# A change to a kernel

A Trainium2 kernel in raw Bass. Each change is traced through the code before it is run; then its result is given, and at the end why.

## The inputs

From the reference program:

~~~python
D_MODEL = 2048
BATCH = 1
SEQ = 256
DEPTH = 2
CHUNK = 64
N_META = 16
N_MIXERS = 2
N_S5_LAYERS = (DEPTH + 1) // 2
N_ATT_LAYERS = DEPTH // 2
EPS = 1e-6
S5_WIDTH = D_MODEL // 2
S5_GROUP = 16
S5_GROUPS = S5_WIDTH // S5_GROUP
S5_STATE = 64
DT_MIN = 1e-3
DT_MAX = 1e-1
HEAD_DIM = 64
N_HEADS = D_MODEL // HEAD_DIM
N_KV = N_HEADS // 8
GQA = N_HEADS // N_KV
Q_WIDTH = N_HEADS * HEAD_DIM
KV_WIDTH = N_KV * HEAD_DIM
WINDOW = 128
WINDOW_CHUNKS = WINDOW // CHUNK
REL_BUCKETS = 32
REL_MAX_DIST = 128
D_FF = 4 * D_MODEL
kernel_name = "hybrid_s5_swa_sink_streaming_trunk"
~~~

The reference program's inputs, by name, type and shape:

~~~text
x: float32 [1, 256, 2048]
meta_tokens: float32 [16, 2048]
norm_mix_gain: float32 [2, 2048]
norm_mlp_gain: float32 [2, 2048]
s5_w_in: float32 [1, 2048, 1024]
s5_log_dt: float32 [1, 64]
s5_a_re: float32 [1, 64, 64]
s5_a_im: float32 [1, 64, 64]
s5_b_re: float32 [1, 64, 64, 16]
s5_b_im: float32 [1, 64, 64, 16]
s5_c_re: float32 [1, 64, 16, 64]
s5_c_im: float32 [1, 64, 16, 64]
s5_d: float32 [1, 1024]
s5_w_glu: float32 [1, 1024, 1024]
s5_b_glu: float32 [1, 1024]
s5_w_out: float32 [1, 1024, 2048]
attn_w_qkv: float32 [1, 2048, 2560]
attn_q_gain: float32 [1, 64]
attn_k_gain: float32 [1, 64]
attn_sinks: float32 [1, 32]
attn_w_o: float32 [1, 2048, 2048]
rel_bias_table: float32 [32, 32]
mlp_w1: float32 [2, 2048, 8192]
mlp_w2: float32 [2, 8192, 2048]
~~~

## The kernel

This version passes the check below. Parts that the changes do not touch are left out, as marked.

~~~python
import math
from contextlib import ExitStack
import numpy as np
import concourse.bass as bass
from concourse import mybir
F32, F32R, I32 = mybir.dt.float32, mybir.dt.float32r, mybir.dt.int32
ACT, ALU, AX = mybir.ActivationFunctionType, mybir.AluOpType, mybir.AxisListType
D, NMETA, SEQ = 2048, 16, 256
L = NMETA + SEQ
KT = D // 128
EPS = 1e-6
WIDTH, GROUPS, GCH, STATE = D // 2, 64, 16, 64
CT = WIDTH // 128
PAIRS = GROUPS // 2
CHUNKS = L // 2
HD, NH, NKV = 64, 32, 4
CHUNK, NC = 64, SEQ // 64
HEADS = NH // NKV
KEYS = 2 * CHUNK + NMETA
MH = NMETA // 2
WIN = slice(MH, MH + 2 * CHUNK)
BLOCK = CHUNK + NMETA
RING = 4
# ... lines 24 to 35 left out
W2_ORDER = [(0, 0), (0, 1), (1, 0), (1, 1), (0, 2), (0, 3), (1, 2), (1, 3)] + [(g, j) for g in (2, 3) for j in range(4)]
W2_BANK = [4, 6, 0, 2]
ENDS = ({7: 0, 15: 1, 19: 2, 23: 3, 27: 4, 31: 5},
        {7: 0, 15: 1, **{16 + k: 2 + g for k, (g, j) in enumerate(W2_ORDER) if j == 3}})
# ... lines 40 to 44 left out
V_GAIN, V_D, V_BGLU, V_QG, V_KG, NVEC = 0, 64, 72, 80, 81, 82
# ... lines 46 to 67 left out
def trunk(nc, x, meta, g_mix, g_mlp, w_in, log_dt, a_re, a_im, b_re, b_im, c_re, c_im, d_skip,
# ... lines 69 to 72 left out
    def sem(name):
        if name not in sems:
            sems[name] = ctx.enter_context(nc.semaphore(name))
        return sems[name]
# ... lines 77 to 85 left out
    META_ENDS = [[KEYS, 4], [MH + 2 * CHUNK, 2], [1, MH]]
# ... lines 87 to 94 left out
    with ctx:
        h = sb("h", [128, KT, L])
        raw = sb("raw", [128, RING, 2, 512])
# ... lines 98 to 107 left out
        acc = ctx.enter_context(nc.psum_tensor("acc", [128, 8, 512], F32))
# ... lines 109 to 112 left out
        whi = at(WS, "whi", [128, RING, 2, 512], F32R)
        wlo = at(WS + 16384, "wlo", [128, RING, 2, 512], F32R)
        hg_hi = at(HG, "hg_hi", [128, KT, L], F32R)
        hg_lo = at(HG + 17408, "hg_lo", [128, KT, L], F32R)
        a_hi = at(A0, "a_hi", [128, CT, L], F32R)
        a_lo = at(A0 + 8704, "a_lo", [128, CT, L], F32R)
# ... lines 119 to 126 left out
        g_hi, g_lo = gt[:, :, 0, :], gt[:, :, 1, :]
# ... lines 128 to 138 left out
        tb = at(AR + 29440, "tb", [128, 2, CHUNKS])
# ... lines 140 to 166 left out
        qn = at(AR + 38912, "qn", [128, 4, SEQ])
        kk = at(AR + 43008, "kk", [128, NKV, (NC + 1) * BLOCK + NMETA])
        qmean = at(AR + 49664, "qmean", [128, SEQ])
# ... lines 170 to 175 left out
        qsq = at(AR + 63552, "qsq", [128, 4, SEQ])
        o_sb = at(AR + 67648, "o_sb", [128, KT, SEQ])
        vpad = at(AR + 67648, "vpad", [128, 2, NMETA + CHUNK + SEQ])
# ... lines 179 to 185 left out
        o_hi = at(HG, "o_hi", [128, KT, SEQ], F32R)
        o_lo = at(HG + 17408, "o_lo", [128, KT, SEQ], F32R)
        hg3 = at(AR + 17408, "hg3", [128, 2, KT, L], F32R)
        hg3_hi, hg3_lo = hg3[:, 0, :, :], hg3[:, 1, :, :]
        gained = [(hg_hi, hg_lo)] * 3 + [(hg3_hi, hg3_lo)]
        def y_of(i):
            return acc[:, 6 + i % 2, 0:L].rearrange("p (r c) -> p r c", r=2)
        out_rows = at(HG, "out_rows", [128, 2, D])
        bias_dram = nc.dram_tensor("bias_by_distance", (NH, NREL), F32, kind="Internal").ap()
        s_raw = [sem(f"raw_landed{k}") for k in range(RING)]
        block = ctx.enter_context(nc.Block())
        def half(h0, i):
            return h0 if i is None else h0 + 32 * i
        def load_half(sp, h0, i, src):
            if h0 >= RING:
                sp.wait_ge(sem("lo_split"), half(h0 - RING + 1, i))
            else:
                sp.wait_ge(sem("in_used"), N_IN - RING + h0 + 1)
            sp.dma_start(raw[:, h0 % RING, :, :], src).then_inc(s_raw[h0 % RING], 16)
        def split_hi(act, h0, i=None):
            k = h0 % RING
            n = 16 * ((N_IN + h0) // RING + 1)
            act.wait_ge(s_raw[k], n if i is None else n + 16 * (32 // RING) * i)
            if h0 >= RING:
                act.wait_ge(sem("half_used"), half(h0 - RING + 1, i))
            nc.scalar.activation(whi[:, k, :, :], raw[:, k, :, :], ACT.Copy).then_inc(sem("hi_split"), 1)
        def split_lo(dve, h0, i=None):
            k = h0 % RING
            dve.wait_ge(sem("hi_split"), half(h0 + 1, i))
            nc.vector.tensor_tensor(wlo[:, k, :, :], raw[:, k, :, :], whi[:, k, :, :],
                                    ALU.subtract).then_inc(sem("lo_split"), 1)
        def mm_half(pe, h0, i, bset, xh, xl, kt, cols, first, last, packed=False, midway=None):
            pe.wait_ge(sem("lo_split"), half(h0 + 1, i))
            k, n_tok = h0 % RING, cols.stop - cols.start
            for t in range(2):
                if t == 1 and midway:
                    midway()
                for j, (w, xx) in enumerate(((whi, xh), (whi, xl), (wlo, xh))):
                    for n in range(4):
                        o = acc[:, bset + n // 2, SEQ * (n % 2):SEQ * (n % 2 + 1)] if packed \
                            else acc[:, 4 * bset + n, 0:n_tok]
                        m = nc.tensor.matmul(o, w[:, k, t, 128 * n:128 * n + 128], xx[:, kt + t, cols],
                                             start=first and t == 0 and j == 0 and not (packed and n % 2),
                                             stop=last and t == 1 and j == 2, skip_group_check=packed)
            m.then_inc(sem("half_used"), 1)
        ALLT, REAL = slice(0, L), slice(NMETA, L)
        def mm_group(pe, h0, i, g0, gi, xh, xl, halves, cols, ready=None):
            if g0 >= 2:
                pe.wait_ge(sem("group_out"), g0 - 1 if gi is None else g0 - 1 + 6 * gi)
            for j in range(halves):
                if ready:
                    ready(j)
                mm_half(pe, h0 + j, i, g0 % 2, xh, xl, 2 * j, cols, j == 0, j == halves - 1)
        def norm_act(act, k, g, cols, written):
            act.wait_ge(*written)
            for t in range(4 * g, 4 * g + 4):
                last = nc.scalar.activation(gained[k][0][:, t, cols], h[:, t, cols], ACT.Copy,
                                            scale=vecs[:, V_GAIN + 16 * k + t:V_GAIN + 16 * k + t + 1])
            last.then_inc(sem("hg_hi_ready"), 1)
# ... lines 245 to 248 left out
        def norm_dve(dve, k, g, cols):
            dve.wait_ge(sem("hg_hi_ready"), 4 * (k - 1) + g + 1)
            for t in range(4 * g, 4 * g + 4):
                last = nc.vector.scalar_tensor_tensor(
# ... lines 253 to 255 left out
            last.then_inc(sem("hg_ready"), 1)
# ... lines 257 to 262 left out
        def norm_pe(pe, k, bank, cols):
            n = cols.stop - cols.start
            pe.wait_ge(sem("ssq_ready"), 4 * k)
            nc.tensor.matmul(acc[:, bank, 0:n], ones, sq6[:, SSQ[3][2], cols], start=True,
# ... lines 267 to 278 left out
            dve.wait_ge(sem("stat_ready"), k + 1)
            nc.vector.tensor_scalar(var[:, cols], acc[:, STAT_BANK[k], 0:n], 1.0 / D, EPS, ALU.mult,
                                    ALU.add).then_inc(sem("var_ready"), 1)
        def norm_root_dve(dve, k, cols):
            dve.wait_ge(sem("rs0_ready"), k)
            link(nc.vector.tensor_copy(rstd[:, cols], rs0[:, cols]))
            newton(rstd[:, cols], var[:, cols], rs0[:, cols])
        def norm_rstd_dve(dve, k, cols):
            norm_var_dve(dve, k, cols)
            norm_root_dve(dve, k, cols)
        def norm_rstd_act(act, k, cols):
            act.wait_ge(sem("var_ready"), k)
            nc.scalar.activation(rs0[:, cols], var[:, cols], ACT.Ln).then_inc(sem("ln_ready"), 1)
            act.wait_ge(sem("ln_ready"), k)
            nc.scalar.activation(rs0[:, cols], rs0[:, cols], ACT.Exp, scale=-0.5).then_inc(sem("rs0_ready"), 1)
        STAT_BANK = [4, 4 * ((G_MLP0 + 1) % 2), 4 * ((G_QKV + 1) % 2), 4 * ((G_MLP1 + 1) % 2)]
        def mlp_pe(pe, H, G, layer, c, cols):
            h0, g0 = H + 32 * c, G + 6 * c
            atok = slice(0, cols.stop - cols.start)
            k = 1 + 2 * layer
            for g in range(2):
                def ready(j):
                    if c == 0 and g == 0 and j % 2 == 0:
                        pe.wait_ge(sem("hg_ready"), 4 * (k - 1) + j // 2 + 1)
                    if c == 0 and g == 0 and j == 6:
                        pe.wait_ge(sem("group_out"), g0)
                        norm_pe(pe, k, STAT_BANK[k], cols)
                if c == 0 and g == 1:
                    pe.wait_ge(sem("var_ready"), k)
                mm_group(pe, h0 + 8 * g, None, g0 + g, None, *gained[k], 8, cols, ready)
            for g in range(4):
                def ready(j):
                    if g == 0 and j % 2 == 0:
                        pe.wait_ge(sem("a_ready"), 16 * layer + 2 * c + j // 2 + 1)
                mm_group(pe, h0 + 16 + 4 * g, None, g0 + 2 + g, None, a_hi, a_lo, 4, atok, ready)
# ... lines 314 to 326 stand in the diff
            for g in range(2):
                def ready(j):
                    if c == 0 and g == 0 and j % 2 == 0:
                        pe.wait_ge(sem("hg_ready"), 8 + j // 2 + 1)
                    if c == 0 and g == 0 and j == 6:
                        pe.wait_ge(sem("group_out"), g0)
                        norm_pe(pe, 3, STAT_BANK[3], REAL)
                if c == 0 and g == 1:
                    pe.wait_ge(sem("var_ready"), 3)
                pe.wait_ge(sem("group_out"), g0 + (2 * g - 2 if c else g - 1))
# ... lines 337 to 343 stand in the diff
                if j == 0 and c == 0:
                    for tb in range(2):
                        for t in range(4):
                            nc.tensor.matmul(acc[:, bank + tb, 128 * t:128 * t + 128],
                                             h[:, 4 * g + t, NMETA + 128 * tb:NMETA + 128 * tb + 128], ident,
                                             start=t == 0, stop=False, is_transpose=True, skip_group_check=True)
                if g == 0 and j % 2 == 0:
                    pe.wait_ge(sem("a_ready"), 16 + 2 * c + j // 2 + 1)
# ... lines 352 to 364 stand in the diff
            k = 1 + 2 * layer
            def a_count(m):
                return 16 * layer + 2 * c + m if i is None else 16 * layer + m + 2 * i
            def low(g):
                dve.wait_ge(sem("a_hi_ready"), a_count(g + 1))
                nc.vector.tensor_tensor(a_lo[:, 4 * g:4 * g + 4, 0:n], asq[:, :, 0:n],
                                        a_hi[:, 4 * g:4 * g + 4, 0:n], ALU.subtract).then_inc(sem("a_ready"), 1)
            for j in range(32):
                ends = ENDS[layer].get(j)
# ... lines 374 to 380 stand in the diff
                            dve.wait_ge(sem("a_sq_ready"), a_count(ends))
                        if layer:
                            dve.wait_ge(sem("low_part"), a_count(ends) - 15)
                            nc.vector.tensor_tensor(rbuf[:, :, 0:n], rbuf[:, :, 0:n], src,
                                                    ALU.add).then_inc(sem("both_parts"), 1)
                            dve.wait_ge(sem("both_parts"), a_count(ends) - 15)
                            src = rbuf[:, :, 0:n]
                        nc.vector.scalar_tensor_tensor(
                            out=rbuf[:, :, 0:n], in0=src, scalar=0.0,
                            in1=view(rstd[:, cols], [[0, 4], [1, n]]),
                            op0=ALU.max, op1=ALU.mult).then_inc(sem("group_out"), 1)
                    else:
                        g = ends - 2
                        dve.wait_ge(sem("group_out"), g0 + ends - 5 if i is None else g0 + ends - 5 + 6 * i)
                        if layer:
                            src = acc[:, W2_BANK[g]:W2_BANK[g] + 2, :]
# ... lines 397 to 403 stand in the diff
                if h0 + j + RING < H_END:
                    split_lo(dve, h0 + j + RING, i)
                if ends in (0, 1):
                    low(ends)
                if last_chunk and ends is not None and ends >= 2 and layer == 0:
                    norm_dve(dve, 2, ends - 2, ALLT)
        def bias_load(eng, k):
            bd = bias_dram
            if k < 2:
                eng.dma_start(bias_w[64 * k:64 * k + 64, :, :],
                              bass.AP(bd.tensor, REL0 - 2 * CHUNK + 1,
                                      [[1, 64], [NREL, NH], [1, 128]])).then_inc(sem("bias_landed"), 16)
            else:
                pr, par = (k - 2) // 2, k % 2
                first = REL0 - NMETA - CHUNK * (2 * pr + par + 1) + 1
                eng.dma_start(bias_m[64 * par:64 * par + 64, pr, :, :],
                              bass.AP(bd.tensor, first, [[1, 64], [NREL, NH], [1, NMETA]])).then_inc(sem("bias_landed"), 16)
        def mlp_act(act, H, G, layer, c, i, cols, last_chunk):
            h0, g0 = (H + 32 * c, G + 6 * c) if i is None else (H, G)
            n = cols.stop - cols.start
            for j in range(32):
                ends = ENDS[layer].get(j)
                if ends == 0 and i is None and c == 0:
                    norm_rstd_act(act, 1 + 2 * layer, cols)
                if h0 + j + RING < H_END:
                    split_hi(act, h0 + j + RING, i)
                if layer == 0 and c == 0 and i is None and j in BIAS_AFTER:
                    if j == BIAS_AFTER[0]:
                        act.wait_ge(sem("bias_stored"), 16)
                        act.wait_ge(sem("g_ready"), CT)
                    bias_load(act, BIAS_AFTER.index(j))
                if ends in (0, 1):
                    cnt = 16 * layer + ends + (2 * c if i is None else 2 * i)
                    if layer:
                        low = 4 * ((g0 + ends) % 2)
                        act.wait_ge(sem("half_used"), half(h0 + j + 1, i))
# ... lines 440 to 442 left out
                    act.wait_ge(sem("group_out"), g0 + ends + 1 if i is None else g0 + ends + 1 + 6 * i)
                    if layer or c or ends or i is not None:
# ... lines 445 to 447 left out
                    nc.scalar.activation(a_hi[:, 4 * ends:4 * ends + 4, 0:n], asq[:, :, 0:n],
                                         ACT.Copy).then_inc(sem("a_hi_ready"), 1)
                if last_chunk and ends is not None and ends >= 2 and layer == 0:
                    norm_act(act, 2, ends - 2, ALLT, (sem("group_out"), g0 + ends + 1))
# ... lines 452 to 454 left out
        ANGLE_PART = [slice(0, 8), slice(8, PAIRS)]
        def P(k):
            return prm[:, k, :]
        def raw_in(k, cols=256):
# ... lines 459 to 463 left out
        def _(sp):
            sp.dma_start(prow[:, 0, :], a_re[0].rearrange("(q g) p -> q (g p)", g=2)).then_inc(sem("par_landed"), 16)
            sp.dma_start(prow[:, 1, :], a_im[0].rearrange("(q g) p -> q (g p)", g=2)).then_inc(sem("par_landed"), 16)
            sp.dma_start(dtrow[:, :], log_dt[0].rearrange("(q g) -> q g", g=2)).then_inc(sem("par_landed"), 16)
            def x_block(b):
                for tb in range(2):
                    sp.dma_start(xs[:, tb, 512 * b:512 * b + 512],
                                 x[0, 128 * tb:128 * tb + 128, 512 * b:512 * b + 512]).then_inc(sem(f"x_landed{b}"), 16)
            def in_weights(k):
                if k < RING:
                    src, dst = w_in[0][512 * k:512 * k + 512, 0:256], raw_in(k)
                else:
                    sp.wait_ge(sem("in_used"), k - RING + 1)
                    src = w_in[0][1024 * (k % 2):1024 * (k % 2) + 1024, 64 * (k - k % 2):64 * (k - k % 2) + 128]
                    dst = raw_in(k % RING, 128)
                sp.dma_start(dst, src.rearrange("(t p) n -> p t n", p=128)).then_inc(s_raw[k % RING], 16)
            sp.dma_start(ms[:, :], meta).then_inc(sem("ms_landed"), 16)
            x_block(0)
            in_weights(0)
            x_block(1)
            for part, b in enumerate((b_re, b_im)):
                sp.dma_start(braw[:, part, :], b[0].rearrange("(q g) p c -> q (g p c)", g=2)).then_inc(sem("b_landed"), 16)
            in_weights(1)
            sp.dma_start(ms2[:, :], bass.AP(meta.tensor, meta.offset,
                                            [[D // 8, 8], [D, NMETA], [1, D // 8]])).then_inc(sem("ms2_landed"), 16)
            x_block(2)
            in_weights(2)
            x_block(3)
            for k in range(3, N_IN):
                in_weights(k)
            def stream(h0, w, n_groups, halves, col0=0):
                for g in range(n_groups):
                    for j in range(halves):
                        src = w[256 * j:256 * j + 256, col0 + 512 * g:col0 + 512 * g + 512]
                        load_half(sp, h0 + halves * g + j, None, src.rearrange("(t p) n -> p t n", p=128))
            def stream_mlp(H, layer):
                with sp.Fori(0, 8) as c:
                    for g in range(2):
                        for j in range(8):
                            src = w1[layer, 256 * j:256 * j + 256, bass.ds(c * 1024 + 512 * g, 512)]
                            load_half(sp, H + 8 * g + j, c, src.rearrange("(t p) n -> p t n", p=128))
                    for k, (g, j) in enumerate(W2_ORDER if layer else [(g, j) for g in range(4) for j in range(4)]):
                        src = w2[layer, bass.ds(c * 1024 + 256 * j, 256), 512 * g:512 * g + 512]
                        load_half(sp, H + 16 + k, c, src.rearrange("(t p) n -> p t n", p=128))
            stream(H_GLU, w_glu[0], 2, 4)
            stream(H_OUT, w_out[0], 4, 4)
            stream_mlp(H_MLP0, 0)
            stream(H_QKV, w_qkv[0], 1, 8, D)
            stream(H_QKV + 8, w_qkv[0], 4, 8)
            for k, (g, j) in enumerate(WO_ORDER):
# ... lines 514 to 524 stand in the diff
            def warm_up(n):
                for _ in range(n):
                    nc.tensor.matmul(acc[:, 0, 0:128], warm[:, :], warm[:, :], start=True, stop=True)
            pe.wait_ge(sem("warm_ready"), 1)
            warm_up(4)
            pe.wait_ge(sem("ident_landed"), 16)
            pe.wait_ge(sem("dt_spread"), 1)
            for k in range(3):
                m = tr(acc[:, 6, PAIRS * k:PAIRS * (k + 1)], prow[:, k, :], ident[0:PAIRS, 0:PAIRS])
            m.then_inc(sem("par_tr"), 1)
            pe.wait_ge(sem("gain_landed"), 16)
            tr(acc[:, 7, 0:KT], vrow[0:KT, :], ident[0:KT, 0:KT]).then_inc(sem("gain_tr"), 1)
            def x_unit(n):
                if n == 0:
                    pe.wait_ge(sem("ms_landed"), 16)
                if n % 2 == 0:
                    pe.wait_ge(sem(f"x_landed{n // 2}"), 32)
                if n >= 2:
                    pe.wait_ge(sem("x_out"), n - 1)
                for t in range(2):
                    k, bank = 2 * n + t, 2 + 2 * (n % 2) + t
                    tr(acc[:, bank, 0:NMETA], ms[:, 128 * k:128 * k + 128], ident[0:NMETA, 0:NMETA])
                    for tb in range(2):
                        m = tr(acc[:, bank, NMETA + 128 * tb:NMETA + 128 * tb + 128],
                               xs[:, tb, 128 * k:128 * k + 128], ident)
                m.then_inc(sem("x_tr"), 1)
            def b_turn(part):
                pe.wait_ge(sem("b_landed"), 32)
                pe.wait_ge(sem("start_out"), part + 1)
                for c in range(GCH):
                    m = tr(acc[:, 6 + part, PAIRS * c:PAIRS * (c + 1)], braw[:, part, c::GCH],
                           ident[0:PAIRS, 0:PAIRS])
                m.then_inc(sem("b_tr"), 1)
            def c_turn(part):
                pe.wait_ge(sem(f"c_landed{part}"), 16 * 8)
                pe.wait_ge(sem("x_out"), 8)
# ... lines 561 to 571 left out
            def in_half(k):
# ... lines 573 to 579 left out
                pe.wait_ge(s_raw[k % RING], 16 * (k // RING + 1))
                for t in range(8):
                    m = nc.tensor.matmul(acc[:, IN_BANK[i], 0:L], raw_in(k % RING, 128)[:, t, :],
# ... lines 583 to 635 left out
            for tb in range(2):
                nc.tensor.matmul(acc[:, 4, NMETA + 128 * tb:NMETA + 128 * tb + 128], ones, dssq[:, tb, :],
                                 start=True, stop=True, skip_group_check=True)
            nc.tensor.matmul(acc[:, 4, 0:NMETA], ones[0:NMETA, :], dssq[0:NMETA, 2, 0:NMETA], start=True, stop=True,
                             skip_group_check=True).then_inc(sem("stat_ready"), 1)
# ... lines 641 to 643 left out
            def responses(power, tiles, last=False):
# ... lines 645 to 650 left out
                for i in tiles:
                    for part in range(2):
                        for q in range(4):
                            m = nc.tensor.matmul(acc[32 * q:32 * q + 32, power, GCH * i:GCH * i + GCH],
# ... lines 655 to 657 left out
                                                 skip_group_check=True)
                if power == 0 and tiles.stop == CT:
                    pe.wait_ge(sem("skip_ready"), 1)
                    nc.tensor.matmul(acc[:, 0, 0:128], ident, skip[:, :, :].rearrange("p i c -> p (i c)"),
                                     start=False, stop=True, skip_group_check=True)
                if last:
                    m.then_inc(sem("kd_tr"), 1)
            def s5_in(i):
# ... lines 666 to 670 left out
                for part in range(2):
                    for r in range(2):
                        for a in range(4):
                            rows = slice(32 * a, 32 * a + 32)
                            m = nc.tensor.matmul(acc[:, 2 + a, CHUNKS * part:CHUNKS * (part + 1)],
                                                 wb[rows, i, 1 - r, part, :], u[rows, i, r::2],
                                                 start=part == 0 and r == 0, stop=r == 1,
                                                 skip_group_check=True)
                m.then_inc(sem("v_ready"), 1)
            def s5_out(i):
                bank = 6 + i % 2
                if i == 0:
                    pe.wait_ge(sem("kd_ready"), 1)
                if i < 2:
                    pe.wait_ge(sem("u_out"), u_count(i + 2))
                if i >= 2:
                    pe.wait_ge(sem("gh_ready"), i - 1)
                for r, power, s in ((0, 0, 0), (1, 1, 0), (1, 0, 1)):
                    nc.tensor.matmul(acc[:, bank, CHUNKS * r:CHUNKS * (r + 1)], kd[:, power, i, :],
                                     u[:, i, s::2], start=r == 0, stop=False, skip_group_check=True)
                if i == 0:
                    pe.wait_ge(sem("ca_ready"), 2)
                pe.wait_ge(sem("zs_ready"), i + 1)
                for zz, parts in ((zs, (1, 0)), (zc, (0, 1))):
                    if zz is zc:
                        pe.wait_ge(*((sem("zc_ready"), i + 1) if i < CT - 1 else (sem("zc_last"), 1)))
                    for r, k in ((0, 0), (0, 1), (1, 0), (1, 1)):
                        part = parts[k]
                        for a in range(4):
                            m = nc.tensor.matmul(
                                acc[32 * a:32 * a + 32, bank, CHUNKS * r + 1:CHUNKS * (r + 1)],
                                ca[:, r, part, i, 32 * a:32 * a + 32], zz[i % 2][:, k, CHUNKS * a:CHUNKS * (a + 1) - 1],
                                start=False, stop=zz is zc and k == 1, skip_group_check=True)
                m.then_inc(sem("y_ready"), 1)
            def glu_part(j, n0):
                pe.wait_ge(sem("g_ready"), 2 * j + 2)
                pe.wait_ge(sem("lo_split"), H_GLU + j + 1)
# ... lines 708 to 716 stand in the diff
                    m.then_inc(sem("half_used"), 1)
            responses(0, range(3))
            s5_in(0)
            responses(0, range(3, CT))
            responses(1, range(CT), last=True)
            s5_in(1)
            in_half(6)
            in_half(7)
            beside = {1: (8,), 2: (9, 10), 3: (11, 12), 4: (13, 14), 5: (15,)}
            for i in range(1, CT - 2):
                s5_in(i + 1)
                s5_out(i - 1)
                for k in beside[i]:
                    in_half(k)
            s5_out(CT - 3)
            s5_in(CT - 1)
            glu_part(0, 0)
            glu_part(1, 0)
            s5_out(CT - 2)
            glu_part(0, 2)
            glu_part(1, 2)
            s5_out(CT - 1)
            for j in (2, 3):
                glu_part(j, 0)
                glu_part(j, 2)
            pe.wait_ge(sem("g_ready"), CT)
            mm_group(pe, H_GLU + 4, None, G_GLU + 1, None, g_hi, g_lo, 4, ALLT)
            for g in range(4):
                def ready(j):
                    if g == 0:
                        pe.wait_ge(sem("z_ready"), j + 1)
                mm_group(pe, H_OUT + 4 * g, None, G_OUT + g, None, a_hi, a_lo, 4, ALLT, ready)
            for c in range(8):
                mlp_pe(pe, H_MLP0, G_MLP0, 0, c, ALLT)
            def kv_stats():
                pe.wait_ge(sem("group_out"), G_QKV + 1)
# ... lines 753 to 762 left out
            def q_stat(n):
# ... lines 764 to 766 left out
                for t in range(4):
                    m = nc.tensor.matmul(acc[32 * t:32 * t + 32, 2, 0:SEQ], block64[:, 0::4], qsq[:, t, :],
                                         start=True, stop=True, skip_group_check=True)
                m.then_inc(sem("q_stat"), 1)
            def q_turn(n):
                pe.wait_ge(sem("q_mean"), n + 1)
                for pr in range(2):
                    m = tr(acc[:, 2, SEQ + 128 * pr:SEQ + 128 * pr + 128], qmean[:, 128 * pr:128 * pr + 128], ident)
                m.then_inc(sem("q_turned"), 1)
            def scores(s):
# ... lines 777 to 783 left out
                for t in range(4):
                    for par in range(2):
                        rows = slice(64 * par, 64 * par + 64)
                        bank, col = (4 + par, KEYS * t) if t < 3 else (6 + par, 2 * KEYS)
                        for cp in range(2):
                            c = 2 * pr + cp
                            keys = kk[rows, n, BLOCK * c:BLOCK * c + 2 * (BLOCK + MH)]
                            m = nc.tensor.matmul(
                                acc[64 * cp:64 * cp + 64, bank, col:col + KEYS].rearrange("p (b k) -> p b k", b=2),
                                qn[rows, t, CHUNK * c:CHUNK * c + CHUNK],
                                keys.rearrange("p (b k) -> p b k", b=2)[:, :, 0:KEYS // 2],
                                start=True, stop=True, skip_group_check=True)
# ... lines 796 to 810 left out
            def values(s):
# ... lines 812 to 815 left out
                halves = [slice(64 * par, 64 * par + 64) for par in range(2)]
                for cp in range(2):
                    for par in range(2):
                        o = acc[halves[par], 7, :].rearrange("p (t c q) -> p t c q", t=4, c=2)[:, :, cp, :]
                        nc.tensor.matmul(o, vw[:, 2 * pr + cp, n, :],
                                         ptw[:, par::2, CHUNK * cp:CHUNK * cp + CHUNK],
                                         start=cp == 0, stop=False, skip_group_check=True)
                for t in range(4):
                    for par in range(2):
                        m = nc.tensor.matmul(acc[halves[par], 7, 128 * t:128 * t + 128], vm[:, n, 2 * t + par, :],
                                             ptm[:, :], start=False, stop=True, skip_group_check=True)
# ... lines 827 to 841 left out
            for g in range(5):
# ... lines 843 to 846 left out
                if g == 1:
                    pe.wait_ge(sem("group_out"), G_QKV)
                if g >= 3:
                    pe.wait_ge(sem("group_out"), G_QKV + g)
                if g == 2:
                    pe.wait_ge(sem("kv_read"), 1)
                def ready(j):
                    if g == 0 and j % 2 == 0:
                        pe.wait_ge(sem("hg_ready"), 4 + j // 2 + 1)
                    if g == 0 and j == 6:
                        pe.wait_ge(sem("group_out"), G_QKV)
# ... lines 858 to 861 left out
                for j in range(8):
# ... lines 863 to 870 left out
                    mm_half(pe, H_QKV + 8 * g + j, None, 4 if g == 1 else 0, hg_hi, hg_lo, 2 * j, REAL, j == 0, j == 7, True,
# ... lines 872 to 874 left out
                    elif g >= 2:
                        attend(g - 2, j)
            values(5)
            for k, (g, j) in enumerate(WO_ORDER):
                if j == 0:
                    if g == 0:
                        pe.wait_ge(sem("group_out"), G_WO)
                    if g == 1:
                        pe.wait_ge(sem("s_read"), 8)
                    if g == 2:
                        pe.wait_ge(sem("group_out"), G_WO + 1)
                if k == 0:
                    pe.wait_ge(sem("o_first"), 1)
                elif g == 0 and (j == 1 or j % 2 == 0):
                    pe.wait_ge(sem("o_ready"), j // 2 + 1)
                mm_half(pe, H_WO + k, None, WO_BANK[g], o_hi, o_lo, 2 * j, slice(0, SEQ), j == 0, j == 7, True,
# ... lines 891 to 896 left out
        def _(act):
# ... lines 898 to 911 left out
            def turns(src, dst_half, dst_full, ready, done):
                act.wait_ge(sem(ready), 1)
                nc.scalar.activation(dst_full, src, ACT.Sin, scale=SIN_FULL)
                nc.scalar.activation(dst_half, src, ACT.Sin, scale=SIN_FULL / 2).then_inc(sem(done), 1)
            def spread(dst, src, ready, n, done):
                act.wait_ge(sem(ready), n)
                for g in range(2):
                    ps = slice(64 * g, 64 * g + 64)
                    op = nc.scalar.activation(dst[ps, :, :].rearrange("p k (q g c) -> p k q g c", g=2, c=GCH)[:, :, :, g, :],
                                              src[ps, :, :, :], ACT.Copy)
# ... lines 922 to 925 left out
            def squares(part):
                act.wait_ge(sem("sums_zero"), 1)
                for b in range(2):
                    cols = slice(1024 * part, 1024 * part + 1024)
# ... lines 930 to 1007 left out
            for i in range(CT):
# ... lines 1009 to 1014 left out
                nc.scalar.activation(tb[:, :, :], y_of(i), ACT.Square, scale=math.sqrt(0.044715)).then_inc(sem("ysq_ready"), 1)
                act.wait_ge(sem("t_made"), i + 1)
                nc.scalar.activation(thb[:, :, :], tb[:, :, :], ACT.Tanh, scale=math.sqrt(2 / math.pi)).then_inc(sem("th_ready"), 1)
# ... lines 1018 to 1022 left out
                nc.scalar.activation(view(g_hi[:, i, :], BY_CHUNK), ghb[:, :, :], ACT.Copy, scale=0.5).then_inc(sem("g_hi_ready"), 1)
# ... lines 1024 to 1026 left out
            for j in range(8):
                if j % 4 == 3:
                    g = j // 4
                    act.wait_ge(sem("half_used"), H_GLU + j + 1)
# ... lines 1031 to 1037 left out
                    for q in range(2):
                        act.wait_ge(*((sem("group_out"), G_GLU + g + 1) if q else (sem("gate_out"), g + 1)))
                        nc.scalar.activation(a_hi[:, 4 * g + 2 * q:4 * g + 2 * q + 2, :], rbuf[:, 2 * q:2 * q + 2, :], ACT.Copy,
                                             scale=0.5).then_inc(sem("z_hi_ready"), 1)
                split_hi(act, H_GLU + j + RING)
            for j in range(16):
                split_hi(act, H_OUT + j + RING)
                if j % 4 == 3:
                    norm_act(act, 1, j // 4, ALLT, (sem("group_out"), G_OUT + j // 4 + 1))
# ... lines 1047 to 1055 left out
            def q_squares(n):
                act.wait_ge(sem("group_out"), G_QKV + 2 + n)
                nc.scalar.activation(qsq[:, :, :], qn[:, :, :], ACT.Square).then_inc(sem("qsq_ready"), 1)
            def exps(s):
# ... lines 1060 to 1064 left out
                for half_ in range(2):
                    act.wait_ge(sem("max_ready"), 2 * s + half_ + 1)
                    hs = slice(4 * half_, 4 * half_ + 4)
# ... lines 1068 to 1078 left out
            def out_rows(s):
# ... lines 1080 to 1083 left out
            def out_hi(n):
                act.wait_ge(sem("o_out"), 2 * n + 2)
                if n == 0:
                    act.wait_ge(sem("half_used"), H_WO)
                    nc.scalar.activation(o_hi[:, 0:2, :], o_sb[:, 0:2, :], ACT.Copy).then_inc(sem("o_hi_first"), 1)
                rows = (slice(None), slice(4 * n if n else 2, 4 * n + 4))
                nc.scalar.activation(o_hi[rows], o_sb[rows], ACT.Copy).then_inc(sem("o_hi_ready"), 1)
            def attend(n, j):
# ... lines 1092 to 1096 left out
                if j == 6:
                    out_rows(2 * n)
                    turned(2 * n + 1)
            for j in range(40):
                if j == 6:
                    norm_rstd_act(act, 2, ALLT)
                if j % 8 == 0 and j >= 24:
                    out_rows(2 * (j // 8 - 3) + 1)
# ... lines 1105 to 1108 left out
                split_hi(act, H_QKV + j + RING)
                g = j // 8
                if j == 7:
                    act.wait_ge(sem("group_out"), G_QKV + 1)
# ... lines 1113 to 1120 left out
            out_rows(5)
            out_hi(2)
            for j in range(32):
                split_hi(act, H_WO + j + RING)
                if j < 8:
                    attend(3, j)
                if j == 8:
                    out_rows(7)
                    out_hi(3)
                if j in WO_ENDS:
                    norm_act(act, 3, WO_ENDS[j], REAL, (sem("group_out"), G_WO + WO_ENDS[j] + 1))
            mlp_act(act, H_MLP1, G_MLP1, 1, 0, None, REAL, False)
            with act.Fori(1, 7) as c:
                mlp_act(act, H_MLP1, G_MLP1, 1, None, c, REAL, False)
            mlp_act(act, H_MLP1, G_MLP1, 1, 7, None, REAL, True)
        @block.gpsimd
        def _(pool):
            tt = nc.gpsimd.tensor_tensor
            rows = [(V_GAIN + 16 * k, (g_mix, g_mlp)[k % 2][k // 2].rearrange("(a b) -> a b", b=128)) for k in (1, 2, 3)]
            rows += [(V_D, d_skip[0].rearrange("(a b) -> a b", b=128)),
                     (V_BGLU, b_glu[0].rearrange("(a b) -> a b", b=128))]
            for r0, src in rows:
                pool.dma_start(vrow[r0:r0 + src.shape[0], :], src).then_inc(sem("vec_landed"), 16)
# ... lines 1144 to 1149 left out
            for part, c in enumerate((c_re, c_im)):
                for t in range(4):
                    for g in range(2):
                        src = c[0].rearrange("(t q g) c p -> t g q c p", t=4, g=2)[t, g]
                        pool.dma_start(craw[:, part, t, 64 * g:64 * g + 64], src).then_inc(sem(f"c_landed{part}"), 16)
# ... lines 1155 to 1190 left out
        def _(dve):
# ... lines 1192 to 1197 left out
            for k, turn in enumerate((SIN_FULL / 2, 0.5, -SIN_FULL / 4)):
# ... lines 1199 to 1206 left out
            def exp_exact(dst, src):
                x_, k_, r_, q_ = P(T0), P(T1), P(T2), P(T3)
                link(ts(x_, src, -87.0, 88.0, ALU.max, ALU.min))
# ... lines 1210 to 1220 left out
                link(stt(out=dst, in0=q_, scalar=1.0, in1=P(T4), op0=ALU.add, op1=ALU.mult))
            def to_nearest(dst, src, magic=MAGIC):
                link(ts(dst, src, magic, magic, ALU.add, ALU.subtract))
# ... lines 1224 to 1320 left out
            def scale(dst, src, swapped, re, im, sign, done):
# ... lines 1322 to 1324 left out
                tt(dst[:, :, :, :], src, f_re, ALU.mult)
                link(tt(btmp[:, :, :, :], swapped, f_im, ALU.mult))
                tt(dst[:, :, :, :], dst[:, :, :, :], btmp[:, :, :, :], ALU.add).then_inc(sem(done), 1)
# ... lines 1328 to 1429 left out
            def s5_cubic(i):
                dve.wait_ge(sem("ysq_ready"), i + 1)
                stt(out=tb[:, :, :], in0=tb[:, :, :], scalar=1.0, in1=y_of(i), op0=ALU.add,
# ... lines 1433 to 1436 left out
            def s5_low(i):
                dve.wait_ge(sem("g_hi_ready"), i + 1)
                stt(out=view(g_lo[:, i, :], BY_CHUNK), in0=ghb[:, :, :], scalar=0.5, in1=view(g_hi[:, i, :], BY_CHUNK),
# ... lines 1440 to 1465 left out
            for j in range(8):
                if j % 4 == 3:
# ... lines 1468 to 1471 left out
                    link(tt(asq[:, :, :], g_hi[:, 4 * g:4 * g + 4, :], g_lo[:, 4 * g:4 * g + 4, :], ALU.add))
                    for q in range(2):
                        part = slice(2 * q, 2 * q + 2)
                        dve.wait_ge(sem("glu_tanh"), 2 * g + q + 1)
                        stt(out=rbuf[:, part, :], in0=rbuf[:, part, :], scalar=1.0, in1=asq[:, part, :],
                            op0=ALU.add, op1=ALU.mult).then_inc(sem("group_out") if q else sem("gate_out"), 1)
                    for q in range(2):
                        dve.wait_ge(sem("z_hi_ready"), 2 * g + q + 1)
                        tiles = slice(4 * g + 2 * q, 4 * g + 2 * q + 2)
                        stt(out=a_lo[:, tiles, :], in0=rbuf[:, 2 * q:2 * q + 2, :], scalar=0.5,
                            in1=a_hi[:, tiles, :], op0=ALU.mult, op1=ALU.subtract).then_inc(sem("z_ready"), 1)
                split_lo(dve, H_GLU + j + RING)
            def residual(G, g, cols):
                n = cols.stop - cols.start
                dst = h[:, 4 * g:4 * g + 4, cols]
                tt(dst, dst, acc[:, 4 * ((G + g) % 2):4 * ((G + g) % 2) + 4, 0:n], ALU.add).then_inc(sem("group_out"), 1)
            for j in range(16):
                if j % 4 == 3:
                    dve.wait_ge(sem("half_used"), H_OUT + j + 1)
                    residual(G_OUT, j // 4, ALLT)
                split_lo(dve, H_OUT + j + RING)
# ... lines 1493 to 1498 left out
            def q_mean(n):
                dve.wait_ge(sem("q_stat"), n + 1)
                ts(qmean[:, :], acc[:, 2, 0:SEQ], EPS, None, ALU.add).then_inc(sem("q_mean"), 1)
            def q_root(n):
                dve.wait_ge(sem("q_turned"), n + 1)
                var_q, root, t = small[:, 14:16, :], small[:, 12:14, :], small[:, 16:18, :]
                v.tensor_copy(var_q, acc[:, 2, SEQ:].rearrange("p (c h x) -> p c h x", c=2, h=HEADS)[:, :, :, 0]
# ... lines 1506 to 1523 left out
            def softmax_max(s, half_):
                n, pr, b = s // 2, s % 2, 6 * (s % 2)
                hs = slice(4 * half_, 4 * half_ + 4)
# ... lines 1527 to 1531 left out
                ends = view(p, META_ENDS)
                link(tt(ends, ends, bias_m[:, pr, first:first + 4, :].rearrange("p h (b k) -> p h b k", b=2), ALU.add))
# ... lines 1534 to 1540 left out
            def softmax_den(s, half_):
                b = 6 * (s % 2)
                hs = slice(4 * half_, 4 * half_ + 4)
# ... lines 1544 to 1554 left out
            def out_low(n):
# ... lines 1556 to 1559 left out
                rows = (slice(None), slice(4 * n if n else 2, 4 * n + 4))
                tt(o_lo[rows], o_sb[rows], o_hi[rows], ALU.subtract).then_inc(sem("o_ready"), 1)
# ... lines 1562 to 1586 left out
            for j in range(40):
# ... lines 1588 to 1590 left out
                if j % 8 == 7:
                    dve.wait_ge(sem("half_used"), H_QKV + j + 1)
                    b = 4 * ((G_QKV + g) % 2)
                    if g == 0:
                        tt(kvb[:, :, :], acc[:, b:b + 4, 0:L], view(rstd[:, :], [[0, 4], [1, L]]),
                           ALU.mult).then_inc(sem("group_out"), 1)
                        dve.wait_ge(sem("group_out"), G_QKV + 1)
# ... lines 1598 to 1602 left out
                    else:
# ... lines 1604 to 1606 left out
                        tt(qn[:, :, :].rearrange("p t (c q) -> p (t c) q", q=CHUNK)[:, :, ::-1],
                           acc[:, FIRST_Q:FIRST_Q + 2, :].rearrange("p b (c q) -> p (b c) q", q=CHUNK),
                           view(rstd[:, REAL], [[0, 4], [1, SEQ]]), ALU.mult).then_inc(sem("group_out"), 1)
# ... lines 1610 to 1619 left out
                split_lo(dve, H_QKV + j + RING)
# ... lines 1621 to 1632 left out
                if j in (11, 12, 13):
                    for n in ((0, 1), (2,), (3,))[j - 11]:
                        ps = slice(64 * (n % 2), 64 * (n % 2) + 64)
# ... lines 1636 to 1649 left out
            for j in range(32):
                if j in WO_ENDS:
                    g = WO_ENDS[j]
                    dve.wait_ge(sem("half_used"), H_WO + j + 1)
                    dst = h[:, 4 * g:4 * g + 4, REAL]
                    tt(dst, dst, acc[:, WO_BANK[g]:WO_BANK[g] + 2, :].rearrange("p b (t n) -> p (b t) n", t=2),
                       ALU.add).then_inc(sem("group_out"), 1)
# ... lines 1657 to 1662 left out
                split_lo(dve, H_WO + j + RING)
# ... lines 1664 to 1667 left out
                if j in WO_ENDS:
                    norm_dve(dve, 3, WO_ENDS[j], REAL)
            mlp_dve(dve, H_MLP1, G_MLP1, 1, 0, None, REAL, False)
            with dve.Fori(1, 7) as c:
                mlp_dve(dve, H_MLP1, G_MLP1, 1, None, c, REAL, False)
            mlp_dve(dve, H_MLP1, G_MLP1, 1, 7, None, REAL, True)
# ... lines 1674 to 1676 left out
def kernel(**inputs):
# ... lines 1678 to 1686 left out
    args.append(nc.dram_tensor("out", (1, SEQ, D), F32, kind="ExternalOutput").ap())
# ... lines 1688 to 1690 left out
~~~

## The check

Each version is built for the chip and then run in the instruction-level simulator with its race detector on. The run must end, and the outputs must be finite and agree with the reference within bounds. A version can fail by a data race, a semaphore race, a deadlock, NaN or inf, wrong values, a read of memory that it has not written, or a refusal by the build. The simulator fills memory that was never written with NaN and refuses most reads of bytes that still belong to an earlier tile.

## Change 1, to the kernel above

~~~diff
--- before.py
+++ after.py
@@ -314,13 +314,13 @@
         def mm_wide(pe, h0, bset, kt, first, last):
             pe.wait_ge(sem("lo_split"), h0 + 1)
             k = h0 % RING
-            for n in range(4):
-                for t in range(2):
-                    cols = slice(128 * n, 128 * n + 128)
-                    nc.tensor.matmul(acc[:, 4 * bset + n, :], whi[:, k, t, cols], hg3[:, :, kt + t, REAL],
+            for t in range(2):
+                for n in range(4):
+                    nc.tensor.matmul(acc[:, 4 * bset + n, :], whi[:, k, t, 128 * n:128 * n + 128], hg3[:, :, kt + t, REAL],
                                      start=first and t == 0, stop=False, skip_group_check=True)
-                    m = nc.tensor.matmul(acc[:, 4 * bset + n, 0:SEQ], wlo[:, k, t, cols], hg3_hi[:, kt + t, REAL],
-                                         start=False, stop=last and t == 1, skip_group_check=True)
+                for n in range(4):
+                    m = nc.tensor.matmul(acc[:, 4 * bset + n, 0:SEQ], wlo[:, k, t, 128 * n:128 * n + 128],
+                                         hg3_hi[:, kt + t, REAL], start=False, stop=last and t == 1, skip_group_check=True)
             m.then_inc(sem("half_used"), 1)
         def mlp1_pe(pe, c):
             h0, g0 = H_MLP1 + 32 * c, G_MLP1 + 6 * c
@@ -337,7 +337,7 @@
                 for j in range(8):
                     ready(j)
                     mm_wide(pe, h0 + 8 * g + j, (g0 + g) % 2, 2 * j, j == 0, j == 7)
-            for kk_, (g, j) in enumerate(W2_ORDER):
+            for kk_, (g, j) in enumerate(W2_ORDER[:28] if c == 7 else W2_ORDER):
                 bank = W2_BANK[g]
                 if j == 0:
                     pe.wait_ge(sem("group_out"), g0 + 1 + g // 2)
@@ -352,13 +352,29 @@
                 pe.wait_ge(sem("lo_split"), h0 + 16 + kk_ + 1)
                 k = (h0 + 16 + kk_) % RING
                 for t in range(2):
-                    for tb in range(2):
-                        rows = slice(128 * tb, 128 * tb + 128)
-                        for n, (xx, w) in enumerate(((a_hi, whi), (a_lo, whi), (a_hi, wlo))):
-                            m = nc.tensor.matmul(acc[:, bank + tb, :], xx[:, 2 * j + t, rows], w[:, k, t, :],
+                    for n, (xx, w) in enumerate(((a_hi, whi), (a_lo, whi), (a_hi, wlo))):
+                        for tb in range(2):
+                            m = nc.tensor.matmul(acc[:, bank + tb, :], xx[:, 2 * j + t, 128 * tb:128 * tb + 128], w[:, k, t, :],
                                                  start=c > 0 and j == 0 and t == 0 and n == 0,
                                                  stop=j == 3 and t == 1 and n == 2, skip_group_check=True)
                 m.then_inc(sem("half_used"), 1)
+            if c == 7:
+                pe.wait_ge(sem("group_out"), g0 + 2)
+                for tb in range(2):
+                    rows = slice(128 * tb, 128 * tb + 128)
+                    for j in range(4):
+                        if tb == 0:
+                            pe.wait_ge(sem("lo_split"), h0 + 28 + j + 1)
+                        k = (h0 + 28 + j) % RING
+                        for t in range(2):
+                            for n, (xx, w) in enumerate(((a_hi, whi), (a_lo, whi), (a_hi, wlo))):
+                                m = nc.tensor.matmul(acc[:, W2_BANK[3] + tb, :], xx[:, 2 * j + t, rows], w[:, k, t, :],
+                                                     start=j == 0 and t == 0 and n == 0,
+                                                     stop=j == 3 and t == 1 and n == 2, skip_group_check=True)
+                        if tb:
+                            m.then_inc(sem("half_used"), 1)
+                    if tb == 0:
+                        m.then_inc(sem("first_rows"), 1)
         def mlp_dve(dve, H, G, layer, c, i, cols, last_chunk):
             h0, g0 = (H + 32 * c, G + 6 * c) if i is None else (H, G)
             n = cols.stop - cols.start
@@ -374,7 +390,11 @@
                 if ends is not None:
                     if ends == 0 and i is None and c == 0:
                         norm_rstd_dve(dve, k, cols)
-                    dve.wait_ge(sem("half_used"), half(h0 + j + 1, i))
+                    split_end = layer and last_chunk and ends == 5
+                    if split_end:
+                        dve.wait_ge(sem("first_rows"), 1)
+                    else:
+                        dve.wait_ge(sem("half_used"), half(h0 + j + 1, i))
                     src = acc[:, 4 * ((g0 + ends) % 2):4 * ((g0 + ends) % 2) + 4, 0:n]
                     if ends < 2:
                         if layer or ends or i is not None or c:
@@ -397,7 +417,11 @@
                             dst = out_rows[:, :, 512 * g:512 * g + 512]
                         else:
                             dst = h[:, 4 * g:4 * g + 4, cols]
-                        if layer and i is None and c == 0:
+                        if split_end:
+                            nc.vector.tensor_tensor(dst[:, 0, :], dst[:, 0, :], src[:, 0, :], ALU.add).then_inc(sem("row_out"), 1)
+                            dve.wait_ge(sem("half_used"), h0 + 32)
+                            nc.vector.tensor_tensor(dst[:, 1, :], dst[:, 1, :], src[:, 1, :], ALU.add).then_inc(sem("row_out"), 1)
+                        elif layer and i is None and c == 0:
                             nc.vector.tensor_copy(dst, src).then_inc(sem("group_out"), 1)
                         else:
                             nc.vector.tensor_tensor(dst, dst, src, ALU.add).then_inc(sem("group_out"), 1)
@@ -514,11 +538,14 @@
                 src = w_o[0, 256 * j:256 * j + 256, 512 * g:512 * g + 512]
                 load_half(sp, H_WO + k, None, src.rearrange("(t p) n -> p t n", p=128))
             stream_mlp(H_MLP1, 1)
-            for g in range(4):
+            for g in range(3):
                 sp.wait_ge(sem("group_out"), G_MLP1 + 44 + g + 1)
                 sp.dma_start(out[0].rearrange("(b p) n -> p b n", p=128)[:, :, 512 * g:512 * g + 512],
                              out_rows[:, :, 512 * g:512 * g + 512]).then_inc(sem("out_landed"), 16)
-            sp.wait_ge(sem("out_landed"), 4 * 16)
+            for tb in range(2):
+                sp.wait_ge(sem("row_out"), tb + 1)
+                sp.dma_start(out[0, 128 * tb:128 * tb + 128, 1536:], out_rows[:, tb, 1536:]).then_inc(sem("out_landed"), 16)
+            sp.wait_ge(sem("out_landed"), 5 * 16)
         @block.tensor
         def _(pe):
             tr = nc.tensor.transpose
@@ -708,9 +735,9 @@
                 if j == 0:
                     pe.wait_ge(*((sem("v_read"), CT) if n0 else (sem("u_out"), u_count(CT - 1))))
                 k = (H_GLU + j) % RING
-                for n in range(n0, n0 + 2):
-                    for t in range(2):
-                        for p, (w, xx) in enumerate(((whi, g_hi), (whi, g_lo), (wlo, g_hi))):
+                for t in range(2):
+                    for p, (w, xx) in enumerate(((whi, g_hi), (whi, g_lo), (wlo, g_hi))):
+                        for n in range(n0, n0 + 2):
                             m = nc.tensor.matmul(acc[:, n, 0:L], w[:, k, t, 128 * n:128 * n + 128], xx[:, 2 * j + t, :],
                                                  start=j == 0 and t == 0 and p == 0, stop=j == 3 and t == 1 and p == 2)
                 if n0:
~~~

### Trace

1. The hunks in order.
- `mm_wide`: `t` becomes the outer loop, four `whi` matmuls then four `wlo` matmuls; banks `4 * bset + n`, `half_used`.
- `mlp1_pe` loop header: `W2_ORDER[:28]` when `c == 7`.
- W2 inner loop: `n` outside `tb`; banks `bank + tb`.
- New block for `c == 7`: group 3 into banks 2 and 3; waits on `group_out` and `lo_split`; increments `half_used` and the new `first_rows`.
- `mlp_dve`: `split_end` waits on `first_rows` in place of `half_used`.
- `mlp_dve`: two adds into `out_rows[:, tb, 1536:]`, new `row_out`, one `group_out` increment gone.
- Sync queue: three group stores, two row stores, `out_landed` target `5 * 16`.
- `glu_part`: `n` becomes the innermost loop; banks `n0`, `n0 + 1`.

2. `mm_wide`: does any bank get `start` after a write of its group? With `first`, `t == 0`: the `whi` matmuls for n = 0 to 3 each carry `start=True` into their own bank over all 512 columns. The `wlo` matmuls follow with `start=False` on columns `0:SEQ`. Each bank still sees whi t0, wlo t0, whi t1, wlo t1. The Trainium skill, "TensorE: Matmul & The Clock Gate", states that matmuls start and end in program order, so the increment on the last `m` covers all sixteen. Closed.

3. W2 inner reorder: `start=c > 0 and j == 0 and t == 0 and n == 0` fires once for tb 0 and once for tb 1, in two different banks, each before any other write of that bank's group. At `c == 0` the transposes of `h` seed the banks and `start` stays false. The order within a bank is as it was.

4. `glu_part`: for j = 0, t = 0, p = 0 both `n0` and `n0 + 1` start, each in bank `n`. `stop` falls on the last write to each bank. The increment under `if n0:` stays on the final `m`. The accumulation per bank is unaltered.

5. The slice: how long is `W2_ORDER`? The literal part holds 8 pairs. The comprehension `[(g, j) for g in (2, 3) for j in range(4)]` adds 2 × 4 = 8. The length is 16. The constants agree: a chunk has 32 halves (`h0 = H_MLP1 + 32 * c`), W1 takes 16, W2 loads at `H + 16 + k`. `ENDS[1]` comes out as {7: 0, 15: 1, 21: 2, 23: 3, 27: 4, 31: 5}. The number 28 is a half index (16 + 12), not a list index. `W2_ORDER[:28]` returns all 16 pairs, so at `c == 7` the main loop still runs group 3 at `kk_` = 12 to 15, and the new block runs it a second time.

6. The last chunk on the PE, with h0 = `H_MLP1 + 224`.
- `kk_` = 12: bank = `W2_BANK[3]` = 2, waits `group_out >= g0 + 2`, `lo_split >= h0 + 29`; slot `(h0 + 28) % 4`.
- `kk_` = 12 to 15 accumulate group 3 in banks 2 and 3 and bring `half_used` to h0 + 29, 30, 31, 32.
- New block: `group_out >= g0 + 2` and `lo_split >= h0 + 29 + j` are already met, so nothing holds the PE.
- tb = 0: 4 × 2 × 3 = 24 matmuls into bank 2, the first with `start`. The last increments `first_rows` to 1.
- tb = 1: 24 matmuls into bank 3, the first with `start`. `half_used` goes to h0 + 33, 34, 35, 36.

7. Are the weights still valid on the second pass? The slots for halves h0 + 28 to h0 + 31 are four distinct ring slots. In `mlp_act` and `mlp_dve`, `split_hi` and `split_lo` run only under `h0 + j + RING < H_END`. The definition of `H_END` is among the lines left out. The sync queue streams nothing after `stream_mlp(H_MLP1, 1)`, so no later raw half exists to split. `start=True` clears the bank's written-bits and the matmul overwrites all 512 columns, so the second pass yields the same sum, not a doubled one, once complete.

8. First DVE add: `dve.wait_ge(sem("first_rows"), 1)`, then `src[:, 0, :]` is bank 2 (`src = acc[:, W2_BANK[g]:W2_BANK[g] + 2, :]`, g = 3). `first_rows` rides on the final bank 2 matmul, and nothing writes bank 2 afterwards. One increment, one wait. On that matmul `tb == 0`, so it carries no `half_used` increment as well. `dst[:, 0, :]` is SBUF, 128 × 512, written in earlier chunks; `group_out >= g0 + ends - 5` is the unchanged guard. One PSUM input on VectorE is legal. This read is ordered.

9. Second DVE add: `dve.wait_ge(sem("half_used"), h0 + 32)`, then `src[:, 1, :]` reads bank 3. Does this wait follow the tb = 1 matmuls? By step 6 the value h0 + 32 is produced by the last matmul of `kk_` = 15 in the main loop, before the new block begins. The wait is therefore met 48 matmuls early. What DVE knows at the read: `first_rows`, which covers the PE up to the end of tb = 0. The 24 tb = 1 matmuls write bank 3 after that point, and no semaphore orders them with the read in either direction: the block has no wait under `tb == 1`. In time, the first add of 512 fp32 columns runs while the first few tb = 1 matmuls start, and the second add begins with bank 3 restarted and partly summed. The Trainium skill, "PSUM — Partial Sum Buffer", states that a TensorE write and a VectorE read in one bank and quadrant at once collide and that readers get wrong data. This is an unordered write and read of bank 3 on every schedule.

10. Is the `half_used` wait itself ambiguous? All increments come from PE matmuls, which complete in order, so h0 + 32 is always reached by the same instruction. The four surplus increments come after every waiter's target. The wait is well defined but names the wrong producer, which makes the fault one of memory order and not of semaphore order.

11. Removed `group_out` increment: G_MLP1 + 48 is never reached. The stores now wait `G_MLP1 + 44 + g + 1` for g = 0 to 2, so 45, 46, 47. With g0 = G_MLP1 + 42, ends 0 to 4 bring the count to g0 + 5 = 47. `norm_act` and `norm_dve` at the last chunk apply to `layer == 0` only. No printed wait needs 48.

12. Stores: `row_out` reaches 1 and 2 on the two adds; each DMA reads `out_rows[:, tb, 1536:]`, 128 × 512, into `out[0, 128 * tb:128 * tb + 128, 1536:]` of the same shape. Five DMAs give 80 = `5 * 16`. The first store reads row block 0 while DVE writes row block 1, which are disjoint bytes. Every wait here can be met, so the run does not hang.

13. Weighing. The three reorders keep each bank's sequence, the new operands are legal, and no wait starves. The fault is step 9: because `[:28]` cuts nothing from 16 entries, `half_used >= h0 + 32` is satisfied before the second pass over bank 3. The race is certain on every schedule and is met at the DVE read of bank 3, before any output is compared. Wrong values in rows 128 to 255, columns 1536 onward, rank second as its consequence. The forecast is a failure by data race on PSUM bank 3.

Verdict before the run: it fails with a data race (chance of passing: 4 in 100).

### Result

The version failed with a data race.

~~~text
PsumBankConflict: PSUM bank conflict (core 0): DVE READ(acc) and the earlier PE WRITE(acc) both use PSUM bank 3, partitions 0-31, and nothing orders them: the earlier instruction is PE instruction #13254 and engine DVE is only synchronized with PE instructions through #13234.
Prior Instruction I-15097 :  PE Matmult out=[dt.float32@acc_set+1536:[[4096, 128], [1, 512]]] in=[dt.float32r@whi_set+3072:[[4096, 128], [1, 512]], dt.float32r@a_lo_set+1760:[[2176, 128], [1, 128]]] start_tensor_calc=False stop_tensor_calc=False tile_size=(128, 128) tile_position=(0, 0) 
Current Instruction I-18775 : DVE TensorTensor wait:S[half_used]>=608 out=[dt.float32@out_rows_set+3584:[[4096, 128], [1, 512]]] in=[dt.float32@out_rows_set+3584:[[4096, 128], [1, 512]], dt.float32@acc_set+1536:[[4096, 128], [1, 512]]] op=AluOpType.add  update:S[row_out]++1
~~~

## Trying a fix

Steps 5 and 9 found this. The DVE wait `half_used>=608` is `h0 + 32`, already met by the main loop; `first_rows` covers PE through #13234. PE #13254 is the 20th `tb == 1` matmul into bank 3 (`a_lo` tile 6, `wlo` not yet reached). `W2_ORDER` needs cutting to 12 entries.

~~~diff
--- before.py
+++ after.py
@@ -338,5 +338,5 @@
                     ready(j)
                     mm_wide(pe, h0 + 8 * g + j, (g0 + g) % 2, 2 * j, j == 0, j == 7)
-            for kk_, (g, j) in enumerate(W2_ORDER[:28] if c == 7 else W2_ORDER):
+            for kk_, (g, j) in enumerate(W2_ORDER[:12] if c == 7 else W2_ORDER):
                 bank = W2_BANK[g]
                 if j == 0:
~~~

With 12 entries the main loop ends at `half_used` = `h0 + 28`, and the `tb == 1` pass brings it to `h0 + 32` on its last matmul, so the second DVE add is ordered. Group 3 is then computed once, behind `group_out >= g0 + 2`, the same guard as before. The risk is the row stores and `row_out`, which the first fault hid; its two increments come in order from DVE, so it weighs little. Chance of passing: 93 in 100.

The patched version passed the check.

The pass confirms that the second add is now ordered behind bank 3 in the simulator; the patched version was not run on a chip. The patch cures the fault and gives up no part of the change; no hunk was tested alone. In the cause, "`wlo` not yet reached" holds only within j = 3, t = 0: that pass had already used `wlo` in j = 0 to 2.

## Why change 1 failed

The rule that decides the case comes from the message and from the Trainium skill, "PSUM — Partial Sum Buffer": two engines may not use one bank and quadrant unordered. That page reports a collision error and wrong data where the two accesses meet in time, so on a chip the read of bank 3 could collide with a matmul's write or take a partial sum (not run). Before the change, `half_used` reached h0 + 32 on the last matmul of group 3, and one add read both banks behind it.

The trace in hindsight. Step 5 decided it by counting 16 pairs in `W2_ORDER`, and step 9 followed the early wait to bank 3. Step 7 rested on the left-out `H_END`, as it said; the patched version reads the same four slots in the block and passes. Step 11 covered printed waits only, and the patched version, which also lacks that `group_out` increment, shows that no wait starves in the simulator. The wrong values ranked second in step 13 were not reached by the failing run and are absent from the patched version.

To carry over. When the tail of a loop is peeled into its own block, count the entries of the sliced list, and recount which instruction now brings each counting semaphore such as `half_used` to the value its reader waits for.
